# A change to a kernel

A Trainium2 kernel in raw Bass. Each change is traced through the code before it is run; then its result is given, and at the end why.

## The inputs

From the reference program:

~~~python
D_MODEL = 1024
BATCH = 1
SEQ = 1024
DEPTH = 1
DEC_BATCH = 8
DEC_SEQ = 8
PAST_LEN = 8192
PAGE_SIZE = 128
MIX_WIDTH = D_MODEL
C_CONV = MIX_WIDTH // 2
C_RWKV = MIX_WIDTH - C_CONV
HEAD_DIM = 64
N_HEADS = C_RWKV // HEAD_DIM
CONV_WIDTH = 31
D_DECAY_LORA = 64
D_AAA_LORA = 64
D_GATE_LORA = 128
D_SHIFT = 3 * C_RWKV + D_DECAY_LORA + D_AAA_LORA + D_GATE_LORA
D_IN = 2 * C_CONV + D_SHIFT
N_EXPERT_GROUPS = 4
EXPERTS_PER_GROUP = 8
TOP_K = 2
D_EXPERT = 256
RMS_EPS = 1e-6
LN_EPS = 1e-5
GN_EPS = 64e-5
RWKV_SPLITS = (C_RWKV, 2 * C_RWKV, 3 * C_RWKV, 3 * C_RWKV + D_DECAY_LORA,
               3 * C_RWKV + D_DECAY_LORA + D_AAA_LORA)
kernel_name = "hymba_conformer_rwkv7_hiermoe_step"
~~~

The reference program's inputs, by name, type and shape:

~~~text
x_prompt: float32 [1, 1024, 1024]
x_sample: float32 [8, 8, 1024]
state_conv: float32 [1, 8, 30, 512]
state_shift: float32 [1, 8, 1792]
state_wkv: float32 [1, 8, 8, 64, 64]
norm1_g: float32 [1, 1024]
w_in: float32 [1, 1024, 2816]
conv_w: float32 [1, 31, 512]
conv_b: float32 [1, 512]
conv_ln_g: float32 [1, 512]
conv_ln_b: float32 [1, 512]
mu_shift: float32 [1, 1792]
w0: float32 [1, 512]
w_decay_up: float32 [1, 64, 512]
a0: float32 [1, 512]
w_aaa_up: float32 [1, 64, 512]
w_gate_up: float32 [1, 128, 512]
k_k: float32 [1, 512]
k_a: float32 [1, 512]
r_k: float32 [1, 512]
gn_g: float32 [1, 512]
gn_b: float32 [1, 512]
w_out: float32 [1, 1024, 1024]
norm2_g: float32 [1, 1024]
w_router_group: float32 [1, 1024, 4]
b_router_group: float32 [1, 4]
w_router_expert: float32 [1, 1024, 32]
b_router_expert: float32 [1, 32]
w_exp_gate: float32 [1, 4, 8, 1024, 256]
w_exp_up: float32 [1, 4, 8, 1024, 256]
w_exp_down: float32 [1, 4, 8, 256, 1024]
norm_f_g: float32 [1024]
~~~

## The kernel

This version passes the check below. Parts that the changes do not touch are left out, as marked.

~~~python
from contextlib import ExitStack
import numpy as np
import concourse.bass as bass
from concourse import mybir
F32 = mybir.dt.float32
U32 = mybir.dt.uint32
ALU = mybir.AluOpType
ACT = mybir.ActivationFunctionType
AX = mybir.AxisListType
P = 128
D = 1024
DC = D // P
# ... lines 13 to 15 left out
N = SEQ + NS
NT = SEQ // P + 1
C = 512
CT = C // P
# ... lines 20 to 22 left out
DS = 1792
ZT = DS // P
# ... lines 25 to 40 left out
BK = 16
NB = 64 // BK
PR = {}
for _n, _c in (("mu", ZT), ("k_k", CT), ("k_a", CT), ("r_k", CT), ("a0", CT), ("gn_g", CT), ("gn_b", CT),
               ("conv_b", CT), ("ln_g", CT), ("ln_b", CT)):
    PR[_n] = (sum(c for _, c in PR.values()), _c)
NPR = sum(c for _, c in PR.values())
# ... lines 48 to 53 left out
def hybrid_decoder_step(nc, x_prompt, x_sample, state_conv, state_shift, state_wkv, norm1_g, w_in, conv_w, conv_b,
# ... lines 55 to 59 left out
    with ctx:
        def sb(name, shape, dt=F32):
            return ctx.enter_context(nc.sbuf_tensor(name, shape, dt))
        def sem(name):
            return ctx.enter_context(nc.semaphore(name))
# ... lines 65 to 72 left out
        mask_ar, mask_ar8 = (masks[:, k:k + 128].rearrange("p (a n) -> p a n", a=2) for k in (256, 384))
# ... lines 74 to 84 left out
        before = chmean
        ones = sb("ones", [P, P])
        prm = sb("prm", [P, NPR])
# ... lines 88 to 105 left out
        O_ZS = 0
# ... lines 107 to 111 left out
        O_CO = O_XR + 5 * D
        O_EX = O_CO + CT * N
        zs = at(O_ZS, ZT, N)
# ... lines 115 to 120 left out
        co = at(O_CO, CT, N)
# ... lines 122 to 129 left out
        ps = ctx.enter_context(nc.psum_tensor("ps", [P, 8, 512], F32))
        yT = at(O_WIN, NT, CT, P)
        conv_tail = at(O_EX, 2, C)
        TG = [(0, 3), (3, 6), (6, SB)]
# ... lines 134 to 137 left out
        PIECES = [(n0, min(n0 + C, N)) for n0 in range(0, N, C)]
        R0, K0, V0, WA0, GL0 = 0, 4, 8, 12, 13
# ... lines 140 to 147 left out
        vtok = [take(2, CT, 64)]
# ... lines 149 to 151 left out
        kb = take(CT, P)
        btok = [take(2, CT, 64)]
# ... lines 154 to 163 left out
        blk, blk_t = take(BK * BK)[0:64, :], take(BK, BK)[0:64, :, :]
# ... lines 165 to 167 left out
        AR = [take(CT, 2, P) for _ in range(2)]
# ... lines 169 to 174 left out
        e_in, e_ex = take(CT, P), take(CT, P)
        MM = take(2, CT, 64)
        bt, kt = take(CT, P), take(CT, P)
        AR.append(take(CT, 2, P))
        e_neg = take(CT, P)
# ... lines 180 to 187 left out
        SS = [take(CT, 64) for _ in range(2)]
        RHS, UU = take(CT, 64), take(CT, 64)
# ... lines 190 to 194 left out
        ktok = [gain[:, c * C:(c + 1) * C].rearrange("p (c h n) -> p c h n", c=2, h=CT) for c in range(2)]
# ... lines 196 to 206 left out
        blk_tmp = MM.rearrange("p c h n -> p (c h n)")[0:64, :]
# ... lines 208 to 287 left out
        def banks(b, n=1):
            return ps[:, b:b + n, :].rearrange("p b n -> p (b n)")
# ... lines 290 to 303 left out
        zs_done, last_done, hx_ready, conv_tap = sem("zs_done"), sem("last_done"), sem("hx_ready"), sem("conv_tap")
# ... lines 305 to 309 left out
        rnb_done, kback_psum, kk_done, gl_tanh, gl_done = (sem(n) for n in ("rnb_done", "kback_psum", "kk_done", "gl_tanh",
                                                                            "gl_done"))
        tails_out = sem("tails_out")
        cmean_psum, cdev_done, csq_done, cvar_part = (sem(n) for n in ("cmean_psum", "cdev_done", "csq_done",
                                                                       "cvar_part"))
# ... lines 315 to 320 stand in the diff
        yl_psum, mm_done, xx_psum, x_done = (sem(n) for n in ("yl_psum", "mm_done", "xx_psum", "x_done"))
        u_out, u_in, blk_done, inv_out, inv_in = (sem(n) for n in ("u_out", "u_in", "blk_done", "inv_out", "inv_in"))
        rhs_psum, rhs_done, u_psum, u_done = (sem(n) for n in ("rhs_psum", "rhs_done", "u_psum", "u_done"))
        s_psum, s_sum, s_done, y_psum, y_done = (sem(n) for n in ("s_psum", "s_sum", "s_done", "y_psum", "y_done"))
        def conv_tile(i, r):
            return co[:, :, i * P:i * P + r]
        def conv_sig(i, r):
            return (yT[:, i + 1, :, :] if i < NT - 2 else kb)[:, :, 0:r]
        def tokens_of(i):
            return P if i < NT - 1 else NS
        def chunks_of(i):
            return 2 if i < NT - 1 else 1
        def level_count(i, k, c):
            return 4 * i + 2 * (k - 4) + c + 1
# ... lines 335 to 341 left out
        yn_done, tr_psum, aff_done, yadd_done = sem("yn_done"), sem("tr_psum"), sem("aff_done"), sem("yadd_done")
# ... lines 343 to 394 left out
        def _(sp):
# ... lines 396 to 419 left out
            def store_tail(k):
# ... lines 421 to 424 left out
                b0, b1 = TG[k - 1]
# ... lines 426 to 436 left out
            def invert_blocks(j):
# ... lines 438 to 452 left out
                if j:
                    sp.wait_ge(xx_psum, level_count(j - 1, 4, 1))
# ... lines 455 to 459 left out
            sp.wait_ge(prod2_done, NT)
# ... lines 461 to 466 left out
            sp.wait_ge(prod_done, NT)
# ... lines 468 to 478 left out
            sp.wait_ge(tok_psum, 3 * NT)
# ... lines 480 to 489 left out
            for hp in range(CT):
                if hp == 1:
                    sp.wait_ge(s_psum, 2 * (NT - 1) + CT)
# ... lines 493 to 583 left out
        def _(pool):
# ... lines 585 to 652 left out
            pool.memset(SS[0], 0.0).then_inc(s_done, 1)
            def scaled_r_k(j):
                r = tokens_of(j)
# ... lines 656 to 667 stand in the diff
                else:
                    pool.wait_ge(zs_done, ZT)
                pool.tensor_tensor(kt[:, :, 0:r], zs[:, K0:K0 + CT, t], e_neg[:, :, 0:r], ALU.mult)\
                    .then_inc(prod2_done, 1)
            def r_times_k(i):
                r = tokens_of(i)
                t = slice(i * P, i * P + r)
                pool.wait_ge(prod2_done, i + 1)
# ... lines 676 to 684 left out
            def y_plus_bonus(i):
                r = tokens_of(i)
                pool.wait_ge(aff_done, i + 1)
# ... lines 688 to 754 left out
        def _(act):
# ... lines 756 to 788 left out
            def decay_tanh(j):
                r = tokens_of(j)
                act.wait_ge(decay_sum, j + 1)
                act.activation(lw[0:r, :], lw[0:r, :], ACT.Tanh, scale=0.5).then_inc(decay_done, 1)
            def iclr_tanh(j):
                r = tokens_of(j)
                act.wait_ge(iclr_psum, j + 1)
                if j:
                    act.wait_ge(prod2_done, j)
# ... lines 798 to 800 left out
                for hp in range(CT):
                    ac = PR["a0"][0] + hp
                    ins = act.activation(th[:, hp, 0:r], banks(b)[:, hp * P:hp * P + r], ACT.Tanh, scale=0.5,
                                         bias=prm[:, ac:ac + 1])
                ins.then_inc(iclr_done, 1)
            def conv_square(p):
# ... lines 807 to 811 left out
                act.activation(sqt[:, :, 0:n1 - n0], co[:, :, n0:n1], ACT.Square).then_inc(csq_done, 1)
            def exps(j):
                r = tokens_of(j)
                if r == P:
                    cum = ps[:, 0:2, :].rearrange("p b (h e n) -> p (b h) e n", h=2, e=2)
                else:
                    cum = banks(0).rearrange("p (h e n) -> p h e n", h=CT, e=2)
                act.wait_ge(c_psum, j + 1)
                if j == 0:
                    act.wait_ge(zs_done, ZT - 1)
# ... lines 822 to 830 stand in the diff
                if q < NCONV:
                    if q % 2 == 0:
# ... lines 833 to 841 left out
                if j >= 2:
                    act.wait_ge(zs_done, j - 1)
# ... lines 844 to 850 left out
                if j == 1:
                    tail_copy(0)
                    act.wait_ge(zs_done, 1)
                    act.activation(zs[0:64, WA0, :], zs[0:64, WA0, :], ACT.Tanh).then_inc(tanh_done, 1)
                if j == 2:
                    tail_copy(1)
                if 2 <= j <= 5:
                    act.wait_ge(zs_done, j)
# ... lines 859 to 863 left out
                    act.activation(ksq, zs[:, K0 + j - 2, :], ACT.Square, scale=prm[:, kc:kc + 1]).then_inc(ksq_done, 1)
# ... lines 865 to 880 left out
            act.wait_ge(cvar_done, len(PIECES))
# ... lines 882 to 884 left out
            def tok_copy(j, m, dst, b):
                act.wait_ge(tok_psum, 3 * j + m + 1)
                if j >= 2:
                    act.wait_ge(y_psum, 2 * (j - 1))
                nc_ = chunks_of(j)
                act.activation(dst[j % 2][:, 0:nc_, :, :], banks(b)[:, 0:nc_ * CT * 64].rearrange(
                    "p (c h n) -> p c h n", c=nc_, h=CT), ACT.Copy).then_inc(tok_done, 1)
            def x_copies(i, k):
                for c in range(2):
                    act.wait_ge(xx_psum, level_count(i, k, c))
                    if k == 4:
                        src = banks(4 + c).rearrange("p (e h n) -> p e h n", e=2, h=CT)
                        for e in range(2):
                            ins = act.activation(X2[e][:, c, :, :], src[:, e, :, :], ACT.Copy)
                        ins.then_inc(x_done, 1)
                    else:
                        src = banks(4 + c)[:, 256:512].rearrange("p (h n) -> p h n", h=CT)
                        act.activation(XF[:, c, :, :], src, ACT.Copy).then_inc(x_done, 1)
            def rhs_copy(n):
                act.wait_ge(rhs_psum, n + 1)
                act.activation(RHS, banks(7)[:, 0:CT * 64].rearrange("p (h n) -> p h n", h=CT), ACT.Copy)\
                    .then_inc(rhs_done, 1)
            def u_copy(n):
                act.wait_ge(u_psum, n + 1)
                act.activation(UU, banks(7)[:, 0:CT * 64].rearrange("p (h n) -> p h n", h=CT), ACT.Copy)\
                    .then_inc(u_done, 1)
            def y_copy(i, c, b):
                act.wait_ge(y_psum, 2 * i + c + 1)
                dst = ytok[i % 2][:, c, :, :] if i < NT - 1 else rkp[:, :, 0:NS]
                act.activation(dst, banks(b)[:, 0:CT * 64].rearrange("p (h n) -> p h n", h=CT), ACT.Copy)\
                    .then_inc(y_done, 1)
            def gn_square(i):
                act.wait_ge(gdev_done, i + 1)
                act.wait_ge(yadd_done, min(i, NT - 3))
                act.activation(groups(gsq[i], i), groups(ytok[i % 2], i), ACT.Square).then_inc(gsq_done, 1)
# ... lines 920 to 923 left out
            def gn_affine(i, b):
                r = tokens_of(i)
                act.wait_ge(tr_psum, i + 1)
                act.wait_ge(yadd_done, i)
                act.wait_ge(gvar_done, min(i + 1, NT - 2))
                g0, b0 = PR["gn_g"][0], PR["gn_b"][0]
                for hp in range(CT):
                    ins = act.activation(gaf[:, hp, 0:r], banks(b)[:, hp * P:hp * P + r], ACT.Identity,
                                         scale=prm[:, g0 + hp:g0 + hp + 1], bias=prm[:, b0 + hp:b0 + hp + 1])
# ... lines 933 to 940 stand in the diff
                act.wait_ge(tail_psum, 5 + g)
                act.activation(shift_tail[g][0:1 + SB, 0:n], banks(7)[0:1 + SB, 0:n], ACT.Copy).then_inc(tail_copied, 1)
            def state_in(hp):
                act.wait_ge(s8_psum, hp + 1)
                act.activation(S8[hp], banks(5).rearrange("p (b n) -> p b n", b=SB), ACT.Copy).then_inc(s8_in, 1)
            for j in range(NT):
# ... lines 947 to 987 stand in the diff
                    act.activation(zs[:, GL0, :], zs[:, GL0, :], ACT.Tanh, scale=0.5).then_inc(gl_tanh, 1)
            conv_tanh(NT - 1)
            gn_root(NT - 3)
            gn_square(NT - 2)
            i8, n8 = NT - 1, 2 * (NT - 1)
# ... lines 993 to 1016 left out
            def sample_tokens():
                act.wait_ge(y8_psum, 1)
                act.activation(ytok[0][:, 0, :, :], banks(7)[:, 0:CT * 64].rearrange("p (h n) -> p h n", h=CT), ACT.Copy)\
                    .then_inc(y_done, 1)
# ... lines 1021 to 1043 left out
            act.activation(r_gd, r_gd, ACT.Exp).then_inc(softmax_done, 1)
            act.wait_ge(softmax_in, 2)
            act.activation(r_ex, r_ex, ACT.Exp).then_inc(softmax_done, 1)
# ... lines 1047 to 1093 left out
        def _(pe):
# ... lines 1095 to 1124 left out
            def conv_tails(k):
# ... lines 1126 to 1128 left out
                else:
                    b0, b1 = TG[k - 1]
# ... lines 1131 to 1179 left out
            def conv_var(p):
                n0, n1 = PIECES[p]
                pe.wait_ge(csq_done, p + 1)
                if p == 0:
                    pe.wait_ge(kk_done, 1)
                else:
                    pe.wait_ge(cvar_done, p)
# ... lines 1187 to 1233 left out
            def cumulate(j):
                r = tokens_of(j)
                pe.wait_ge(lw_done, j + 1)
                if j:
                    pe.wait_ge(tok_done, 3 * j)
                else:
                    pe.wait_ge(z_ready, ZT - 1)
# ... lines 1241 to 1249 left out
            def heads(dst, lhs, rhs, first=True, last=True, alone=False):
                for hp in range(CT):
                    for p in (0, 64):
                        h = slice(p, p + 64)
                        ins = pe.matmul(dst[h, hp * 64:hp * 64 + 64], lhs[h, hp, :], rhs[h, hp, :],
                                        start=alone or (first and hp == 0), stop=alone or last, skip_group_check=True)
                return ins
            def to_tokens(j, b, src):
                for c in range(chunks_of(j)):
                    for hp in range(CT):
                        for p in (0, 64):
                            h = slice(p, p + 64)
                            ins = pe.matmul(banks(b)[h, (c * CT + hp) * 64:(c * CT + hp + 1) * 64],
                                            src[h, hp, c * 64:c * 64 + 64], ident[h, h], start=True, stop=True)
# ... lines 1264 to 1269 stand in the diff
                            h = slice(p, p + 64)
                            ins = pe.matmul(banks(2 + c)[h, hp * P:(hp + 1) * P], lhs[h, hp, t],
                                            AR[j % 3][h, hp, :, t], start=True, stop=True)
                ins.then_inc(done, 1)
            def level_y(i, k):
                for c in range(2):
                    if k == 4:
                        pe.wait_ge(inv_in, 16 * 2 * NB * (i + 1))
                        if i:
                            pe.wait_ge(x_done, level_count(i, 4, 0) - 1)
                        x = XX[:, 0, c, :, :]
                    else:
                        pe.wait_ge(x_done, level_count(i, 4, c))
# ... lines 1283 to 1285 left out
            def level_x(i, k):
                for c in range(2):
                    pe.wait_ge(mm_done, level_count(i, k, c))
                    xt = (XX[:, 1] if k == 4 else X2[1])[:, c, :, :]
                    if k == 4:
                        heads(banks(4 + c)[:, 0:256], xt, MM[:, c, :, :], alone=True)
                    heads(banks(4 + c)[:, 256:512], MM[:, c, :, :], xt, alone=True)\
                        .then_inc(xx_psum, 1)
            def chain_rhs(i, c):
                n = 2 * i + c
                pe.wait_ge(s_done, n + 1)
                pe.wait_ge(u_done, n)
                if c == 0:
                    pe.wait_ge(gk_done, i + 1)
                    pe.wait_ge(tok_done, 3 * i + 3)
                heads(banks(7)[:, 0:256], GK[i % 2][:, c, :, 0, :], vtok[i % 2][:, c, :, :], last=False)
                heads(banks(7)[:, 0:256], AR[i % 3][:, :, 0, c * 64:c * 64 + 64], SS[n % 2], first=False)\
                    .then_inc(rhs_psum, 1)
            def chain_u(i, c):
                n = 2 * i + c
                pe.wait_ge(rhs_done, n + 1)
                if c == 0:
                    pe.wait_ge(x_done, level_count(i, 5, 1))
                heads(banks(7)[:, 0:256], XF[:, c, :, :], RHS, alone=True).then_inc(u_psum, 1)
# ... lines 1310 to 1317 stand in the diff
                pe.wait_ge(gk_done, i + 2)
                dst = banks(2 + c)[:, 0:256]
                heads(dst, AR[i % 3][:, :, 1, t], SS[n % 2], last=False)
                heads(dst, GK[i % 2][:, c, :, 1, :], vtok[i % 2][:, c, :, :], first=False, last=False)
                heads(dst, GB1[i % 2][:, c, :, :], UU, first=False).then_inc(y_psum, 1)
# ... lines 1323 to 1329 left out
            def to_channels(i, b):
                pe.wait_ge(yn_done, i + 1)
                for c in range(chunks_of(i)):
                    for hp in range(CT):
                        for p in (0, 64):
                            h = slice(p, p + 64)
                            ins = pe.matmul(banks(b)[h, hp * P + c * 64:hp * P + c * 64 + 64],
                                            ytok[i % 2][h, c, hp, :], ident[h, h], start=True, stop=True)
                ins.then_inc(tr_psum, 1)
            def gate(i, b):
                r = tokens_of(i)
                pe.wait_ge(aff_done, i + 1)
# ... lines 1342 to 1346 left out
            def state_in(hp):
                if hp == 0:
                    pe.wait_ge(s_loaded, 32 * CT)
                    pe.wait_ge(x_done, level_count(NT - 2, 5, 1))
                else:
                    pe.wait_ge(s8_in, hp)
                for b in range(SB):
                    ins = pe.transpose(banks(5)[:, b * 64:b * 64 + 64], s_raw[hp][:, b, :], ident[0:64, 0:64])
                ins.then_inc(s8_psum, 1)
            cumulate(0)
            conv_mean(2)
            conv_var(1)
            conv_var(2)
# ... lines 1360 to 1436 stand in the diff
            bonus(NT - 1)
            i8, n8 = NT - 1, 2 * (NT - 1)
            pe.wait_ge(tok_done, 3 * NT)
            pe.wait_ge(y_done, n8)
            pe.wait_ge(gk_done, NT)
            pe.wait_ge(s8_in, CT)
            pe.wait_ge(a8_done, CT)
            q8 = i8 % 2
            heads(banks(2)[:, 0:256], GK[q8][:, 0, :, 0, :], vtok[q8][:, 0, :, :], last=False)
# ... lines 1446 to 1464 left out
            heads(banks(3)[:, 0:256], XX[:, 1, 0, :, :], RHS, alone=True).then_inc(u_psum, 1)
# ... lines 1466 to 1470 left out
            heads(banks(4)[:, 0:256], UU, GB1[2][:, 0, :, :], first=False).then_inc(y_psum, 1)
            def new_states(hp):
# ... lines 1473 to 1481 left out
                ins.then_inc(s_psum, 1)
            def states_back(hp):
                pe.wait_ge(s8_done, hp + 1)
                if hp == 0:
                    pe.wait_ge(y_done, n8 + 1)
# ... lines 1487 to 1498 left out
            def sample_to_tokens():
                pe.wait_ge(aff_done, NT - 2)
# ... lines 1501 to 1543 left out
            for i in range(NT):
# ... lines 1545 to 1552 left out
                if i == 3:
                    pe.wait_ge(y_done, 2 * NT)
# ... lines 1555 to 1642 left out
        def _(dve):
# ... lines 1644 to 1655 left out
            def scale(i):
# ... lines 1657 to 1703 left out
            def conv(n):
                for _ in range(n):
# ... lines 1706 to 1713 left out
                    for m, (dst, src) in enumerate(((dst_p, src_p), (dst_s, src_s))):
                        if k == 0:
                            bias = prm[:, PR["conv_b"][0] + c:PR["conv_b"][0] + c + 1]
                            dve.tensor_scalar(dst, src, w, bias, ALU.mult, ALU.add).then_inc(conv_tap, 1)
# ... lines 1718 to 1727 left out
            def decay_half(j):
                r = tokens_of(j)
                dve.wait_ge(decay_done, j + 1)
                dve.tensor_scalar(lw[0:r, :], lw[0:r, :], 0.5, 0.5, ALU.mult, ALU.add).then_inc(lw_done, 1)
            def norms_wide(j):
                r = tokens_of(j)
                dve.wait_ge(kback_psum, j)
                dve.tensor_copy(rnb[0:r, :].rearrange("p (h n) -> p h n", n=64), rn[0:r, j, :].unsqueeze(2)
                                .broadcast_to([r, 8, 64])).then_inc(rnb_done, 1)
            def keys(j):
# ... lines 1738 to 1740 left out
                for hp in range(CT):
                    ins = dve.scalar_tensor_tensor(out=kn[:, hp, 0:r], in0=zs[:, K0 + hp, j * P:j * P + r],
                                                   scalar=prm[:, k0 + hp:k0 + hp + 1],
# ... lines 1744 to 1746 left out
                link(dve.scalar_tensor_tensor(out=kb[:, :, 0:r], in0=th[:, :, 0:r], scalar=1.0, in1=kn[:, :, 0:r],
                                              op0=ALU.add, op1=ALU.mult))
                k1 = PR["k_a"][0]
                for hp in range(CT):
                    ins = dve.tensor_scalar(th[:, hp, 0:r], th[:, hp, 0:r], prm[:, k1 + hp:k1 + hp + 1],
                                            om_ka[:, hp:hp + 1], ALU.mult, ALU.add)
# ... lines 1753 to 1766 stand in the diff
                dve.wait_ge(cmean_psum, p + 1)
                dve.tensor_tensor(co[:, :, n0:n1], co[:, :, n0:n1], banks(7)[:, 0:n1 - n0].unsqueeze(1)
                                  .broadcast_to([P, CT, n1 - n0]), ALU.subtract).then_inc(cdev_done, 1)
            def conv_eps(p):
                n0, n1 = PIECES[p]
                dve.wait_ge(cvar_part, p + 1)
                dst = conv_rstd[0][:, n0:n1] if n1 <= SEQ else conv_rstd[1]
                dve.tensor_scalar(dst, banks(6)[:, 0:n1 - n0], LN_EPS, None, ALU.add).then_inc(cvar_done, 1)
            for q, t in enumerate(ORDER):
# ... lines 1776 to 1792 left out
                if j >= 1:
                    dve.wait_ge(zs_done, j)
# ... lines 1795 to 1801 left out
                dve.scalar_tensor_tensor(out=zs[:, t - 8, SEQ:N].rearrange("p (b t) -> p b t", b=SB),
                                         in0=zd[:, SEQ:N].rearrange("p (b t) -> p b t", b=SB), scalar=mu,
                                         in1=zsm[:, :, 1:], op0=ALU.mult, op1=ALU.add).then_inc(zs_done, 1)
                dve.wait_ge(zs_done, j + 1)
# ... lines 1806 to 1826 left out
            def over(m, nc_):
                return m.unsqueeze(1).unsqueeze(1).broadcast_to([P, nc_, CT, 64])
            def first_level(j, mask):
                nc_ = chunks_of(j)
                gb = ps[:, 2:2 + nc_, :].rearrange("p c (h e n) -> p c h e n", h=CT, e=2)
                pt = PT[j % 2][:, 0:nc_]
                dve.wait_ge(gb_psum, j + 1)
                if j >= 2:
# ... lines 1835 to 1840 stand in the diff
                    .then_inc(gb_done, 1)
            def masked_k(j, mask):
                nc_ = chunks_of(j)
                dve.wait_ge(gk_psum, j + 1)
                dve.tensor_tensor(GK[j % 2][:, 0:nc_].rearrange("p c h e n -> p (c h) (e n)"),
                                  ps[:, 2:2 + nc_, :].rearrange("p c (h n) -> p (c h) n", h=CT),
                                  mask.rearrange("p e n -> p (e n)").unsqueeze(1).broadcast_to([P, nc_ * CT, P]),
                                  ALU.mult).then_inc(gk_done, 1)
            def level_masks(i, k):
                for c in range(2):
                    dve.wait_ge(yl_psum, level_count(i, k, c))
                    dve.tensor_tensor(MM[:, c], banks(4 + c)[:, 0:256].rearrange("p (h n) -> p h n", h=CT),
                                      mask_lv[:, k - 4, :].unsqueeze(1).broadcast_to([P, CT, 64]), ALU.mult)\
                        .then_inc(mm_done, 1)
            half = BK // 2
            whole = blk.rearrange("p (i j) -> p i j", i=BK)
            pair = blk_wide[:, 0:2 * (half * BK + half)].rearrange("p (d x) -> p d x", d=2)[:, :, 0:half * BK].rearrange(
# ... lines 1858 to 1872 stand in the diff
                for n, (left, right, out) in enumerate(((whole[:, 0:half, 0:half], up, part),
                                                        (part, whole[:, half:BK, half:BK], up))):
                    link(dve.tensor_tensor(tmp, left.unsqueeze(2).broadcast_to([64, half, half, half]),
                                           right.rearrange("p k j -> p j k").unsqueeze(1)
                                           .broadcast_to([64, half, half, half]), ALU.mult))
                    link(dve.tensor_reduce(out, tmp, AX.X, ALU.add))
                dve.tensor_copy(blk_t, whole.rearrange("p i j -> p j i")).then_inc(blk_done, 1)
# ... lines 1880 to 1886 stand in the diff
                                  ALU.mult).then_inc(s_done, 1)
            dve.wait_ge(cstd_done, 1)
# ... lines 1889 to 1906 stand in the diff
                dve.wait_ge(ln_sig, i + 1)
                v = conv_tile(i, r)
                dve.scalar_tensor_tensor(out=v, in0=conv_sig(i, r), scalar=1.0, in1=v, op0=ALU.add, op1=ALU.mult)\
                    .then_inc(ln_done, 1)
            def gn_centre(i):
                y = groups(ytok[i % 2], i)
                m = gsum[:, 0:y.shape[1]]
                dve.wait_ge(y_done, 2 * i + 2)
# ... lines 1915 to 1917 left out
            def gn_variance(i):
                v = gvar[:, 0:4 * chunks_of(i)]
                dve.wait_ge(gsq_done, i + 1)
                dve.wait_ge(yn_done, i)
                link(dve.tensor_reduce(v, groups(gsq[i], i), AX.X, ALU.add))
                dve.tensor_scalar(v, v, 1.0 / HD, GN_EPS, ALU.mult, ALU.add).then_inc(gvar_done, 1)
# ... lines 1924 to 1927 left out
            def bonus_v(i):
                r = tokens_of(i)
                dve.wait_ge(rk_psum, i + 1)
                dve.tensor_tensor(yT[:, i, :, 0:r], banks(bonus_bank(i)).rearrange("p (h n) -> p h n", h=CT)[:, :, 0:r],
                                  zs[:, V0:V0 + CT, i * P:i * P + r], ALU.mult).then_inc(rk_used, 1)
            def gated(i, b):
                r = tokens_of(i)
                dve.wait_ge(gate_psum, i + 1)
                dve.wait_ge(yadd_done, i + 1)
                dve.tensor_tensor(yT[:, i, :, 0:r], yT[:, i, :, 0:r],
                                  banks(b).rearrange("p (h n) -> p h n", h=CT)[:, :, 0:r], ALU.mult)\
                    .then_inc(mix_done, 1)
            for hp in range(CT):
                c0 = PR["r_k"][0] + hp
                ins = dve.tensor_scalar(sum_rk[:, hp, :], headsum[:, :], prm[:, c0:c0 + 1], None, ALU.mult)
            link(ins)
# ... lines 1944 to 2010 stand in the diff
                return dve.tensor_tensor(V8[hp % 2], vtok[i8 % 2][:, 0, hp, :].unsqueeze(1).broadcast_to([P, SB, 64]),
                                         rows8, ALU.mult)
            def u_rows(hp):
                dve.tensor_tensor(U8[hp % 2], UU[:, hp, :].unsqueeze(1).broadcast_to([P, SB, 64]), rows8, ALU.mult)\
# ... lines 2015 to 2023 left out
            dve.tensor_copy(UU, banks(3)[:, 0:CT * 64].rearrange("p (h n) -> p h n", h=CT)).then_inc(u_done, 1)
            dve.wait_ge(u_done, n8 + 1)
            dve.wait_ge(tok_done, 3 * NT)
            def sample_state(hp):
                dve.wait_ge(s_psum, n8 + hp + 1)
                link(dve.tensor_tensor(S8[hp], banks(S_NEW[hp]).rearrange("p (b n) -> p b n", b=SB), S8[hp], ALU.add))
                dve.tensor_tensor(S8[hp], S8[hp], e_in[:, hp, 0:64].rearrange("p (b t) -> p b t", b=SB)[:, :, ST - 1]
                                  .unsqueeze(2).broadcast_to([P, SB, 64]), ALU.mult).then_inc(s8_done, 1)
# ... lines 2032 to 2107 left out
            def first(out, values, top, n, key):
# ... lines 2109 to 2305 left out
~~~

## The check

Each version is built for the chip and then run in the instruction-level simulator with its race detector on. The run must end, and the outputs must be finite and agree with the reference within bounds. A version can fail by a data race, a semaphore race, a deadlock, NaN or inf, wrong values, a read of memory that it has not written, or a refusal by the build. The simulator fills memory that was never written with NaN and refuses most reads of bytes that still belong to an earlier tile.

## Change 1, to the kernel above

~~~diff
--- before.py
+++ after.py
@@ -315,6 +315,7 @@
         cvar_done, cstd_done = sem("cvar_done"), sem("cstd_done")
         ln_step, ln_sig, ln_done = sem("ln_step"), sem("ln_sig"), sem("ln_done")
         c_psum, e_done, prod_done, prod2_done = sem("c_psum"), sem("e_done"), sem("prod_done"), sem("prod2_done")
+        ar_done, ln_aff = sem("ar_done"), sem("ln_aff")
         tok_psum, tok_done = sem("tok_psum"), sem("tok_done")
         gb_psum, gk_psum, gb_done, gk_done, pt_done = (sem(n) for n in (
             "gb_psum", "gk_psum", "gb_done", "gk_done", "pt_done"))
@@ -656,12 +657,14 @@
                 t = slice(j * P, j * P + r)
                 pool.wait_ge(kk_done, j + 1)
                 link(pool.tensor_tensor(zs[:, K0:K0 + CT, t], zs[:, K0:K0 + CT, t], th[:, :, 0:r], ALU.mult))
-                pool.wait_ge(e_done, j + 1)
+                pool.wait_ge(e_done, 3 * j + 1)
                 if j >= 3:
                     pool.wait_ge(y_psum, 2 * (j - 2))
-                pool.tensor_tensor(AR[j % 3][:, :, 1, 0:r], zs[:, R0:R0 + CT, t], e_in[:, :, 0:r], ALU.mult)
+                pool.tensor_tensor(AR[j % 3][:, :, 1, 0:r], zs[:, R0:R0 + CT, t], e_in[:, :, 0:r], ALU.mult)\
+                    .then_inc(ar_done, 1)
                 if r == P:
                     pool.tensor_copy(e_last[j % 3], e_in.rearrange("p h (c n) -> p h c n", c=2)[:, :, :, 63])
+                pool.wait_ge(e_done, 3 * j + 2)
                 if j >= 1:
                     pool.wait_ge(tok_psum, 3 * j)
                     pool.wait_ge(gk_psum, j)
@@ -822,9 +825,9 @@
                 if j:
                     act.wait_ge(prod_done, j)
                     act.wait_ge(prod2_done, j)
-                act.activation(e_neg[:, :, 0:r], cum[:, :, 0, :], ACT.Exp, scale=-1.0)
-                act.activation(e_ex[:, :, 0:r], cum[:, :, 1, :], ACT.Exp)
                 act.activation(e_in[:, :, 0:r], cum[:, :, 0, :], ACT.Exp).then_inc(e_done, 1)
+                act.activation(e_neg[:, :, 0:r], cum[:, :, 0, :], ACT.Exp, scale=-1.0).then_inc(e_done, 1)
+                act.activation(e_ex[:, :, 0:r], cum[:, :, 1, :], ACT.Exp).then_inc(e_done, 1)
             for q, t in enumerate(ORDER):
                 pr = banks(3 * (q % 2), 3)
                 act.wait_ge(proj_done, q + 1)
@@ -933,8 +936,15 @@
                 ins.then_inc(aff_done, 1)
             def conv_tanh(i):
                 r = tokens_of(i)
-                act.wait_ge(ln_step, 4 * i + 4)
+                act.wait_ge(ln_step, 2 * i + 2)
                 act.wait_ge(ln_done, i)
+                g0, b0 = PR["ln_g"][0], PR["ln_b"][0]
+                for c in range(CT):
+                    v = co[:, c, i * P:i * P + r]
+                    ins = act.activation(v, v, ACT.Identity, scale=prm[:, g0 + c:g0 + c + 1],
+                                         bias=prm[:, b0 + c:b0 + c + 1])
+                ins.then_inc(ln_aff, 1)
+                act.wait_ge(ln_aff, i + 1)
                 act.activation(conv_sig(i, r), conv_tile(i, r), ACT.Tanh).then_inc(ln_sig, 1)
             def shift_tail_copy(g):
                 n = (min(4 * g + 4, ZT) - 4 * g) * P
@@ -947,41 +957,40 @@
                 i = j - 1
                 if j >= 3:
                     gn_root(j - 3)
-                if j:
-                    rhs_copy(2 * i)
                 if j < NT - 1:
                     decay_tanh(j + 1)
-                if j:
-                    x_copies(i, 4)
+                tok_copy(j, 0, vtok, 0)
                 if j < NT - 1:
                     iclr_tanh(j + 1)
-                tok_copy(j, 0, vtok, 0)
+                if j:
+                    rhs_copy(2 * i)
+                    x_copies(i, 4)
                 tok_copy(j, 1, btok, 1)
                 if j:
+                    conv_tanh(i)
+                tok_copy(j, 2, ktok, 0)
+                if j:
                     x_copies(i, 5)
+                    u_copy(2 * i)
                 if j >= 3:
-                    gn_affine(j - 3, 0)
-                if j:
-                    u_copy(2 * i)
-                tok_copy(j, 2, ktok, 0)
+                    gn_affine(j - 3, 1)
                 if j:
                     y_copy(i, 0, 2)
                 if j == NT - 1:
                     state_in(0)
                     state_in(1)
+                if j:
+                    rhs_copy(2 * i + 1)
                 if j < NT - 1:
                     exps(j + 1)
-                if j:
-                    rhs_copy(2 * i + 1)
-                if j >= 2:
-                    gn_square(j - 2)
                 if j:
                     u_copy(2 * i + 1)
                 if j == NT - 1:
                     state_in(2)
                     state_in(3)
-                if j:
-                    conv_tanh(i)
+                if j >= 2:
+                    gn_square(j - 2)
+                if j:
                     y_copy(i, 1, 3)
                 if j == 0:
                     act.wait_ge(zs_done, ZT)
@@ -1264,6 +1273,8 @@
                 ins.then_inc(tok_psum, 1)
             def gram(j, lhs, done):
                 for c in range(chunks_of(j)):
+                    if j >= 2:
+                        pe.wait_ge(y_done, 2 * j - 3 + c)
                     t = slice(c * 64, c * 64 + 64)
                     for hp in range(CT):
                         for p in (0, 64):
@@ -1310,8 +1321,8 @@
             def chain_s(i, c):
                 n = 2 * i + c
                 pe.wait_ge(u_done, n + 1)
-                heads(banks(6)[:, 0:256], ktok[i % 2][:, c, :, :], vtok[i % 2][:, c, :, :], last=False)
-                heads(banks(6)[:, 0:256], btok[i % 2][:, c, :, :], UU, first=False).then_inc(s_psum, 1)
+                heads(banks(7)[:, 0:256], ktok[i % 2][:, c, :, :], vtok[i % 2][:, c, :, :], last=False)
+                heads(banks(7)[:, 0:256], btok[i % 2][:, c, :, :], UU, first=False).then_inc(s_psum, 1)
             def chain_y(i, c):
                 n = 2 * i + c
                 t = slice(c * 64, c * 64 + 64)
@@ -1360,77 +1371,72 @@
             for j in range(NT):
                 i = j - 1
                 r = tokens_of(j)
+                if j == 0:
+                    pe.wait_ge(cvar_done, len(PIECES))
+                pe.wait_ge(prod_done, j + 1)
+                pe.wait_ge(ar_done, j + 1)
+                pe.wait_ge(gk_done, j)
+                gram(j, bt, gb_psum)
                 if j < NT - 1:
                     pe.wait_ge(kk_done, j + 1)
-                    if j == 0:
-                        pe.wait_ge(cvar_done, len(PIECES))
-                    if j >= 2:
-                        pe.wait_ge(s_sum, 2 * j - 2)
                     decay(j + 1, 6)
+                if j == 0:
+                    pe.wait_ge(zs_done, ZT - 1)
+                to_tokens(j, 0, zs[:, V0:V0 + CT, j * P:j * P + r])
                 if j:
                     if j >= 2:
                         pe.wait_ge(rk_used, j - 1)
                     if j >= 4:
                         pe.wait_ge(mix_done, j - 3)
                     level_y(i, 4)
-                    chain_rhs(i, 0)
-                pe.wait_ge(prod_done, j + 1)
-                pe.wait_ge(prod2_done, j + 1)
-                if j:
-                    pe.wait_ge(gk_done, j)
-                    pe.wait_ge(y_done, 2 * j - 2)
-                gram(j, bt, gb_psum)
-                if j:
-                    level_x(i, 4)
                 if j < NT - 1:
                     pe.wait_ge(decay_sum, j + 2)
                     iclr(j + 1)
-                if j == 0:
-                    pe.wait_ge(zs_done, ZT - 1)
-                to_tokens(j, 0, zs[:, V0:V0 + CT, j * P:j * P + r])
+                if j:
+                    chain_rhs(i, 0)
+                    level_x(i, 4)
+                to_tokens(j, 1, bt)
+                pe.wait_ge(prod2_done, j + 1)
+                pe.wait_ge(gb_done, j + 1)
+                gram(j, kt, gk_psum)
                 if j:
                     level_y(i, 5)
-                to_tokens(j, 1, bt)
+                pe.wait_ge(tok_done, 3 * j + 1)
+                to_tokens(j, 0, kt)
                 if j < NT - 1:
                     pe.wait_ge(iclr_done, j + 2)
                     key_norms(j + 1)
                 if j:
                     level_x(i, 5)
-                pe.wait_ge(tok_done, 3 * j + 1)
                 if j >= 3:
-                    to_channels(j - 3, 0)
-                pe.wait_ge(gb_done, j + 1)
-                gram(j, kt, gk_psum)
-                if j:
-                    chain_u(i, 0)
-                if j >= 3:
-                    pe.wait_ge(aff_done, j - 2)
-                to_tokens(j, 0, kt)
-                if j:
-                    if j < NT - 1:
-                        pe.wait_ge(kk_done, j + 2)
-                    chain_s(i, 0)
-                    chain_y(i, 0)
-                if j < NT - 1:
-                    cumulate(j + 1)
+                    pe.wait_ge(tok_done, 3 * j + 2)
+                    to_channels(j - 3, 1)
                 if j == NT - 1:
                     state_in(0)
                     state_in(1)
                 if j:
-                    chain_rhs(i, 1)
+                    chain_u(i, 0)
                     if j == NT - 1:
                         pe.wait_ge(tok_done, 3 * NT)
                     bonus(i)
-                    chain_u(i, 1)
+                    chain_s(i, 0)
+                    chain_y(i, 0)
+                    chain_rhs(i, 1)
+                if j < NT - 1:
+                    pe.wait_ge(tok_done, 3 * j + 3)
+                    if j >= 3:
+                        pe.wait_ge(aff_done, j - 2)
+                    cumulate(j + 1)
                 if j == NT - 1:
                     state_in(2)
+                if j:
+                    chain_u(i, 1)
                 if j >= 3:
                     gate(j - 3, 4)
-                if j:
-                    chain_s(i, 1)
                 if j == NT - 1:
                     state_in(3)
                 if j:
+                    chain_s(i, 1)
                     chain_y(i, 1)
             pe.wait_ge(s_sum, 2 * (NT - 1))
             pe.wait_ge(rk_used, NT - 1)
@@ -1753,14 +1759,15 @@
                 ins.then_inc(kk_done, 1)
             def scaled_a_b(j):
                 r = tokens_of(j)
-                dve.wait_ge(e_done, j + 1)
+                dve.wait_ge(e_done, 3 * j + 2)
+                if j >= 1:
+                    dve.wait_ge(tok_psum, 3 * j - 1)
+                dve.scalar_tensor_tensor(out=bt[:, :, 0:r], in0=kb[:, :, 0:r], scalar=0.5, in1=e_neg[:, :, 0:r],
+                                         op0=ALU.mult, op1=ALU.mult)
+                dve.wait_ge(e_done, 3 * j + 3)
                 if j >= 3:
                     dve.wait_ge(y_psum, 2 * (j - 2))
                 dve.scalar_tensor_tensor(out=AR[j % 3][:, :, 0, 0:r], in0=kn[:, :, 0:r], scalar=-1.0, in1=e_ex[:, :, 0:r],
-                                         op0=ALU.mult, op1=ALU.mult)
-                if j >= 1:
-                    dve.wait_ge(tok_psum, 3 * j - 1)
-                dve.scalar_tensor_tensor(out=bt[:, :, 0:r], in0=kb[:, :, 0:r], scalar=0.5, in1=e_neg[:, :, 0:r],
                                          op0=ALU.mult, op1=ALU.mult).then_inc(prod_done, 1)
             def conv_centre(p):
                 n0, n1 = PIECES[p]
@@ -1835,6 +1842,9 @@
                     dve.wait_ge(u_out, 16 * 2 * NB * (j - 1))
                 link(dve.tensor_tensor(pt, gb[:, :, :, 0, :], over(mask[:, 0, :], nc_), ALU.mult))
                 dve.tensor_tensor(pt, pt, over(eye2, nc_), ALU.add).then_inc(pt_done, 1)
+            def first_gb(j, mask):
+                nc_ = chunks_of(j)
+                gb = ps[:, 2:2 + nc_, :].rearrange("p c (h e n) -> p c h e n", h=CT, e=2)
                 if j >= 2:
                     dve.wait_ge(y_psum, 2 * (j - 1))
                 dve.tensor_tensor(GB1[j % 2 if j < NT - 1 else 2][:, 0:nc_], gb[:, :, :, 1, :], over(mask[:, 1, :], nc_), ALU.mult)\
@@ -1858,15 +1868,15 @@
                 "p d (i j) -> p d i j", j=BK)[:, :, :, 0:half]
             def small_blocks(j):
                 dve.wait_ge(u_in, 16 * (j + 1))
-                if j:
-                    dve.wait_ge(xx_psum, level_count(j - 1, 5, 1))
                 for k in range(half - 2, 0, -1):
                     n = half - 1 - k
-                    tmp = blk_tmp[:, 0:2 * k * n].rearrange("p (d i j) -> p d i j", d=2, i=k)
+                    tmp = blk_t.rearrange("p i j -> p (i j)")[:, 0:2 * k * n].rearrange("p (d i j) -> p d i j", d=2, i=k)
                     link(dve.tensor_tensor(tmp, pair[:, :, 0:k, k:k + 1].broadcast_to([64, 2, k, n]),
                                            pair[:, :, k:k + 1, k + 1:half].broadcast_to([64, 2, k, n]), ALU.mult))
                     link(dve.tensor_tensor(pair[:, :, 0:k, k + 1:half], pair[:, :, 0:k, k + 1:half], tmp, ALU.add))
             def whole_blocks(j):
+                if j:
+                    dve.wait_ge(xx_psum, level_count(j - 1, 5, 1))
                 tmp = blk_tmp.rearrange("p (i j k) -> p i j k", i=half, j=half)
                 part = blk_t.rearrange("p i j -> p (i j)")[:, 0:half * half].rearrange("p (i k) -> p i k", i=half)
                 up = whole[:, 0:half, half:BK]
@@ -1880,7 +1890,7 @@
             def new_state(i, c):
                 n = 2 * i + c
                 dve.wait_ge(s_psum, n + 1)
-                dve.tensor_tensor(SS[1 - n % 2], banks(6)[:, 0:256].rearrange("p (h n) -> p h n", h=CT), SS[n % 2],
+                dve.tensor_tensor(SS[1 - n % 2], banks(7)[:, 0:256].rearrange("p (h n) -> p h n", h=CT), SS[n % 2],
                                   ALU.add).then_inc(s_sum, 1)
                 dve.wait_ge(s_sum, n + 1)
                 dve.tensor_tensor(SS[1 - n % 2], SS[1 - n % 2], e_last[i % 3][:, :, c:c + 1].broadcast_to([P, CT, 64]),
@@ -1889,18 +1899,13 @@
             def conv_norm(i, s):
                 r = tokens_of(i)
                 if s:
-                    dve.wait_ge(ln_step, 4 * i + s)
+                    dve.wait_ge(ln_step, 2 * i + s)
                 v = conv_tile(i, r)
                 rstd = conv_rstd[0][:, i * P:i * P + P] if r == P else conv_rstd[1]
-                g0, b0 = PR["ln_g"][0], PR["ln_b"][0]
                 if s == 0:
                     ins = dve.reciprocal(rstd, rstd)
-                elif s == 1:
+                else:
                     ins = dve.tensor_tensor(v, v, rstd.unsqueeze(1).broadcast_to([P, CT, r]), ALU.mult)
-                elif s == 2:
-                    ins = dve.tensor_tensor(v, v, prm[:, g0:g0 + CT].unsqueeze(2).broadcast_to([P, CT, r]), ALU.mult)
-                else:
-                    ins = dve.tensor_tensor(v, v, prm[:, b0:b0 + CT].unsqueeze(2).broadcast_to([P, CT, r]), ALU.add)
                 ins.then_inc(ln_step, 1)
             def conv_swish(i):
                 r = tokens_of(i)
@@ -1944,67 +1949,65 @@
             link(dve.tensor_tensor(eye2, ident[:, 0:64], ident[:, 64:128], ALU.add))
             dve.memset(x_flat, 0.0)
             for j in range(NT - 1):
+                first_level(j, mask_ar)
                 decay_add(j + 1)
+                if j:
+                    level_masks(j - 1, 4)
+                first_gb(j, mask_ar)
+                norms_wide(j + 1)
+                decay_half(j + 1)
                 if j >= 2:
                     gn_centre(j - 2)
-                if j:
-                    level_masks(j - 1, 4)
                 if j >= 3:
                     gn_inverse(j - 3)
-                first_level(j, mask_ar)
-                norms_wide(j + 1)
-                if j:
-                    level_masks(j - 1, 5)
-                decay_half(j + 1)
-                keys(j + 1)
-                masked_k(j, mask_ar)
-                small_blocks(j)
-                if j:
-                    new_state(j - 1, 0)
-                whole_blocks(j)
                 if j:
                     conv_norm(j - 1, 0)
                     conv_norm(j - 1, 1)
+                masked_k(j, mask_ar)
+                if j:
+                    level_masks(j - 1, 5)
+                small_blocks(j)
+                whole_blocks(j)
+                if j:
+                    new_state(j - 1, 0)
+                keys(j + 1)
+                if j:
+                    bonus_v(j - 1)
+                    conv_swish(j - 1)
                 scaled_a_b(j + 1)
-                if j:
-                    conv_norm(j - 1, 2)
-                    conv_norm(j - 1, 3)
+                if j >= 3:
+                    gated(j - 3, 4)
+                if j:
                     new_state(j - 1, 1)
                 if j >= 2:
                     gn_variance(j - 2)
-                if j:
-                    bonus_v(j - 1)
-                    conv_swish(j - 1)
-                else:
+                if j == 0:
                     dve.wait_ge(gl_tanh, 1)
                     dve.tensor_scalar(zs[:, GL0, :], zs[:, GL0, :], 0.5, 0.5, ALU.mult, ALU.add).then_inc(gl_done, 1)
-                if j >= 3:
-                    gated(j - 3, 4)
             i8, n8 = NT - 1, 2 * (NT - 1)
+            first_level(i8, mask_ar8)
+            level_masks(i8 - 1, 4)
+            first_gb(i8, mask_ar8)
             gn_centre(i8 - 2)
-            level_masks(i8 - 1, 4)
             gn_inverse(i8 - 3)
-            first_level(i8, mask_ar8)
-            level_masks(i8 - 1, 5)
-            masked_k(i8, mask_ar8)
             conv_norm(i8 - 1, 0)
             conv_norm(i8 - 1, 1)
+            masked_k(i8, mask_ar8)
+            level_masks(i8 - 1, 5)
             small_blocks(i8)
+            whole_blocks(i8)
             new_state(i8 - 1, 0)
-            whole_blocks(i8)
-            gn_variance(i8 - 2)
-            for k in range(2, 4):
-                conv_norm(i8 - 1, k)
-            new_state(i8 - 1, 1)
             bonus_v(i8 - 1)
             gated(i8 - 3, 4)
+            new_state(i8 - 1, 1)
+            gn_variance(i8 - 2)
             dve.wait_ge(rk_done, NT)
             for hp in range(CT):
                 dve.tensor_tensor(A8[hp], AR[i8 % 3][:, hp, 0, 0:64].unsqueeze(1).broadcast_to([P, SB, 64]),
                                   seqmask[:, :, :], ALU.mult).then_inc(a8_done, 1)
             conv_swish(i8 - 1)
             bonus_v(i8)
-            for k in range(4):
+            for k in range(2):
                 conv_norm(i8, k)
             rows8 = rowmask[:, :].unsqueeze(2).broadcast_to([P, SB, 64])
             def v_rows(hp):
~~~

### Trace

1. Hunks in order.
- Semaphores `ar_done` and `ln_aff` are added.
- Pool `scaled_r_k`: e_done thresholds become 3j+1 and 3j+2; AR half 1 increments `ar_done`.
- `exps`: e_in, e_neg, e_ex, each incrementing e_done.
- `conv_tanh`: affine moves to ScalarE, in place on `co`; ln_step is 2 per tile.
- ScalarE loop is reordered; `gn_affine` reads bank 1.
- `gram`: y_done wait per c. `chain_s`: bank 6 becomes 7. PE loop is reordered; `to_channels` goes to bank 1.
- `scaled_a_b`: bt before AR half 0.
- `first_level` is split; `small_blocks` uses blk_t as scratch and its xx_psum wait moves to `whole_blocks`; `new_state` reads bank 7; `conv_norm` has two steps; the DVE loop and tail are reordered.

2. e_done. NT = 9. Before `exps(j)` the count is 3j. Pool needs e_in (3j+1), then e_neg (3j+2). DVE needs e_neg (3j+2) for bt and e_ex (3j+3) for AR. All increments come from the ScalarE queue, which is strict FIFO, so each value names one instruction. Overwrites of the three buffers still follow `prod_done, j` and `prod2_done, j`. Any e_done wait in omitted lines cannot be checked.

3. AR and bt. Does `gram(j, bt)` see both AR halves without prod2_done? It waits prod_done j+1, which the AR half 0 op after bt increments, and ar_done j+1 for half 1. The WAR on AR[j%3] stays at y_psum 2(j-2), i.e. `chain_y(j-3)`. bt waits tok_psum 3j-1, the `to_tokens(j-1, 1, bt)` count. e_last reaches `new_state` through prod2_done, which PE waits for before `chain_s`.

4. Banks 2 and 3. `gram(j, bt)` overwrites chain_y(j-2, c), whose copy is y_done 2(j-2)+c+1 = 2j-3+c, the exact new wait: j=2 gives 1 and 2, j=8 has one chunk and gives 13. At j=1 their last reader was masked_k(0), and `gk_done, j` holds. `gram(j, kt)` waits gb_done j+1, now from `first_gb`, behind `first_level` on DVE. `chain_y` waits gk_done i+2.

5. At j=0, can `gram(0)` hit bank 3 while the last projection (odd q, banks 3 to 5) is being evacuated? The removed prod2_done 1 implied zs_done 14. What remains includes cvar_done 3, which needs conv_square(2) on ScalarE and `conv_eps` on DVE; PE issues conv_mean(2) after every projection. The ScalarE and DVE call positions are in omitted lines, so by this wait it closes only if those calls follow the q loops. Nothing printed contradicts that.

6. Bank 7 carries rhs, u, s in turn. chain_u waits rhs_done; chain_s waits u_done n+1; the next chain_rhs waits s_done n+1. The memset gives 1 and new_state(n) makes it n+2, so chain_rhs(n+1) needs new_state(n). For n=0,1,15 the sequence holds. Each group opens with a start at hp 0 on each half; the halves are different quadrants. Bank 6 no longer holds s, so the removed s_sum and `kk_done, j+2` waits guarded nothing else printed there; decay(j+1) still follows kk_done j+1. The tail still waits s_sum 16.

7. Bank 1. `to_channels(j-3, 1)` follows tok_done 3j+2, the btok copy. `cumulate(j+1)` writes banks 0 and 1 after tok_done 3j+3 and aff_done j-2. At j=8 there is no cumulate, and `bonus(7)` comes before an aff_done wait. If `bonus_bank(7)` were 1, it would race gn_affine(5, 1). That function is omitted. The wait before bonus(7) is tok_done 3*NT = 27, the copy of bank 0; bank 1 would need only 26. That points to bank 0, where the wait suffices.

8. bonus(i) for i<7. level_y waits rk_used, so it shares bank 4 or 5. It now follows chain_u(i, 0), which waits x_done for (i, 5, 1), so both X banks are drained. gate in bank 4 comes later still. The next level_y waits rk_used j-1 and mix_done j-3, both supplied in DVE's previous trip.

9. blk_t as scratch. Largest use is 2·3·4 = 24 elements of 256, on the same 64 partitions. The old xx_psum wait also implied that DMAs reading blk_t had finished. Is that lost? `level_masks(j-1, 5)` precedes `small_blocks(j)` and waits on level_y work issued after PE's `inv_in, 16*2*NB*(i+1)`, so those DMAs are complete. MM as blk_tmp is written only after the wait, now in `whole_blocks`. `link` orders tmp reuse.

10. Convolution. ln_step reaches 2i+2 per tile; the tail gives 18 for i=8, matching conv_tanh(8). Each affine has [P,1] scale and bias, giving v·g+b as before; the Trainium skill gives ACTIVATE as func(scale·in+bias). The tanh waits ln_aff i+1. Scratch yT[:, i+1] is read by conv_swish(i) before bonus_v(i+1). For i=7 scratch is kb; the last reader scaled_a_b(8) precedes prod_done 9, hence gram(8), hence tok_copy(8, 1), before conv_tanh(7).

11. ytok. y_copy(j-1, 0) reuses the slot that to_channels(j-3) read; gn_affine(j-3) waits tr_psum j-2 earlier on ScalarE. gn_square(j-2) reads the other slot.

12. Deadlock, middle trip j=4. PE: gram, decay, V tokens, level_y 4, iclr, rhs(6), level_x 4, bt, gram kt, level_y 5, kt, norms, level_x 5, to_channels(1), u(6), bonus(3), s, y, rhs(7), cumulate(5), u(7), gate(1), s, y. ScalarE meets root, decay, tokens, iclr, rhs, x, tokens, tanh, tokens, x, u, affine, y, rhs, exps, u, square, y in a compatible order. DVE's gated(1) before new_state(3, 1) needs gate_psum 2, issued before chain_s(3, 1), and yadd_done 2, from an aff_done ScalarE has already supplied. keys(5) now follows new_state(3, 0), needing only chain_s(3, 0). If pool ran scaled_r_k(5) before r_times_k(3), bonus(3) would block; pool's loop is omitted, while r_times_k waits for prod2_done i+1. At j=8 each state_in(hp) finds the matching s8_in in order.

13. Weighing. No printed line gives a fault. The riskiest new access is blk_t in small_blocks, closed by `level_masks(j-1, 5)` behind PE's inv_in wait; next are bonus(7) and gram(0), which rest partly on omitted lines. The forecast is that the version passes.

Verdict before the run: it passes the check (chance of passing: 75 in 100).

### Result

The version deadlocked.

~~~text
DeadlockException: Deadlock detected!
simulate(): machine quiescent with 25 timeline(s) still parked — deadlock:
  core 0 I-10007: parked on SemWait { wait: SyncWait { sync_type: semaphore, id: 184, ant_name: Some("s_psum"), wait_mode: sem_ge_imm, wait_value: Some(15), wait_reg: None }, receive_overhead_ns: 7 }
  core 0 I-1599: parked on SemWait { wait: SyncWait { sync_type: semaphore, id: 205, ant_name: Some("aff_done"), wait_mode: sem_ge_imm, wait_value: Some(6), wait_reg: None }, receive_overhead_ns: 8 }
  core 0 I-2608: parked on SemWait { wait: SyncWait { sync_type: semaphore, id: 182, ant_name: Some("u_psum"), wait_mode: sem_ge_imm, wait_value: Some(15), wait_reg: None }, receive_overhead_ns: 8 }
  core 0 I-386: parked on SemWait { wait: SyncWait { sync_type: semaphore, id: 187, ant_name: Some("y_psum"), wait_mode: sem_ge_imm, wait_value: Some(16), wait_reg: None }, receive_overhead_ns: 0 }
  core 0 I-7017: parked on SemWait { wait: SyncWait { sync_type: semaphore, id: 194, ant_name: Some("s8_in"), wait_mode: sem_ge_imm, wait_value: Some(1), wait_reg: None }, receive_overhead_ns: 29 }
[cut]
~~~

## Trying a fix

The cut message shows PE in `state_in(1)` awaiting `s8_in` 1, ScalarE in `u_copy(14)` awaiting `u_psum` 15, and DVE in `new_state(7, 0)` awaiting `s_psum` 15. The wait for `aff_done` 6 is likely Pool's `y_plus_bonus(5)`; the owner of `y_psum` 16 is not identifiable. At j=8 the changed PE loop issues `state_in(0)` and `state_in(1)` before `chain_u(7, 0)`, the only source of `u_psum` 15. ScalarE reaches its `state_in(0)`, the source of `s8_in` 1, only after `u_copy(14)`, `gn_affine(5, 1)` and `y_copy(7, 0, 2)`. Moving `chain_u(i, 0)` behind PE's pair closed the cycle. `y_copy` also needs `y_psum` 15, so PE's pair must follow `chain_y(7, 0)`. Hoisting ScalarE's pair instead would write `S8` earlier, over memory whose layout is left out.

~~~diff
--- before.py
+++ after.py
@@ -1412,7 +1412,4 @@
                     pe.wait_ge(tok_done, 3 * j + 2)
                     to_channels(j - 3, 1)
-                if j == NT - 1:
-                    state_in(0)
-                    state_in(1)
                 if j:
                     chain_u(i, 0)
@@ -1422,4 +1419,8 @@
                     chain_s(i, 0)
                     chain_y(i, 0)
+                if j == NT - 1:
+                    state_in(0)
+                    state_in(1)
+                if j:
                     chain_rhs(i, 1)
                 if j < NT - 1:
~~~

PE now supplies `u_psum` 15, `s_psum` 15 and `y_psum` 15 before it asks for `s8_in` 1, and ScalarE then meets both state copies ahead of `rhs_copy(15)`. `state_in(2)` and `state_in(3)` already match. No count changes. The new risk is bank 5 after `bonus(7)`: the passing kernel issued that bonus between two transposes into bank 5, so it likely uses another bank. A tail race hidden by the deadlock remains possible. Chance of passing: 82 in 100.

The patched version passed the check.

The run confirms that the deadlock is gone and that the bank 5 order holds in the simulator; the patched version was not run on a chip. It cures the fault. "PE's pair must follow `chain_y(7, 0)`" is too wide: only `state_in(1)` waits for `s8_in`, so `state_in(0)` could have stayed early. Its place ahead of `chain_u(7, 0)` is given up. The choice against hoisting ScalarE's pair leans on the left-out layout of `S8`.

## Why change 1 failed

An engine that waits on a semaphore issues nothing behind that wait, so an increment placed later in its own queue cannot help to release it. This comes from the code and the Trainium skill's "Debugging Trainium Hangs", which names unsatisfiable waits as a cause of hangs. Before the change PE issued both calls after `chain_u`, `chain_s` and `chain_y`, in step with ScalarE's `u_copy` and `y_copy`. A chip would hang too.

The trace in hindsight. Step 12 went wrong: "At j=8 each state_in(hp) finds the matching s8_in in order." Only the relative order of the `state_in` calls was considered, not what stands between them. The hand run of j = 4 omits those calls, so it could not expose the cycle.

Writing j = 8 out as two printed lists shows it. PE has `state_in(0)`, `state_in(1)`, `chain_u(7, 0)`. ScalarE has `u_copy(14)`, `gn_affine(5, 1)`, `y_copy(7, 0, 2)`, `state_in(0)`. The reply that PE's second call needs stands last in ScalarE's list, and the first entry there needs the last one in PE's.

Step 13 repeated the miss with "No printed line gives a fault": the PE and ScalarE lines that form the cycle are all printed. The patched version changes only PE's list.

To carry over. When a reorder moves a handshake, or other work across it, on one engine's queue, write out both queues for the trip that contains it. Check that every reply a round waits for is issued ahead of anything depending on work behind that wait.
